# A change to a kernel

A Trainium2 kernel in Tile for eight cores. Each change is traced through the code before it is run; then its result is given, and at the end why.

## The reference

~~~python
import math
import jax, jax.numpy as jnp
from jax import lax
import numpy as np
D_MODEL = 1024
BATCH = 1
SEQ = 256
DEPTH = 2
D_RNN = D_MODEL
RG_HEADS = 4
RG_BLOCK = D_RNN // RG_HEADS
RG_CONV_WIDTH = 4
RG_C = 8.0
D_CONV = D_MODEL
CONV_KERNEL = 31
D_FF = D_MODEL * 7 // 2
N_EXPERTS = 8
TOP_K = 2
D_FF_EXPERT = D_MODEL * 7 // 2
RMS_EPS = 1e-6
LN_EPS = 1e-5
kernel_name = "hybrid_rglru_conformer_moe_trunk"
def rms_norm(x, g):
    x32 = x.astype(jnp.float32)
    y = x32 * lax.rsqrt(jnp.mean(x32 * x32, axis=-1, keepdims=True) + RMS_EPS)
    return (y * g.astype(jnp.float32)).astype(x.dtype)
def layer_norm(x, g, b):
    x32 = x.astype(jnp.float32)
    mu = jnp.mean(x32, axis=-1, keepdims=True)
    xc = x32 - mu
    var = jnp.mean(xc * xc, axis=-1, keepdims=True)
    y = xc * lax.rsqrt(var + LN_EPS) * g.astype(jnp.float32) + b.astype(jnp.float32)
    return y.astype(x.dtype)
def causal_depthwise_conv(x, w, b):
    width, chans = w.shape
    y = lax.conv_general_dilated(
        x, w[:, None, :].astype(x.dtype), window_strides=(1,), padding=[(width - 1, 0)],
        dimension_numbers=("NWC", "WIO", "NWC"), feature_group_count=chans)
    return y + b
def rg_lru(x, gate_a_w, gate_a_b, gate_x_w, gate_x_b, lam):
    bsz, seq, ch = x.shape
    xh = x.reshape(bsz, seq, RG_HEADS, RG_BLOCK)
    r = jax.nn.sigmoid((jnp.einsum("bshi,hij->bshj", xh, gate_a_w) + gate_a_b).astype(jnp.float32))
    i = jax.nn.sigmoid((jnp.einsum("bshi,hij->bshj", xh, gate_x_w) + gate_x_b).astype(jnp.float32))
    r = r.reshape(bsz, seq, ch)
    i = i.reshape(bsz, seq, ch)
    log_a = -RG_C * r * jax.nn.softplus(-lam.astype(jnp.float32))
    a = jnp.exp(log_a)
    mult = jnp.sqrt(-jnp.expm1(2.0 * log_a))
    u = mult * (i * x.astype(jnp.float32))
    def combine(left, right):
        a1, b1 = left
        a2, b2 = right
        return a1 * a2, a2 * b1 + b2
    _, h = lax.associative_scan(combine, (a, u), axis=1)
    return h.astype(x.dtype)
def recurrent_block(h, w_in, conv_w, conv_b, ga_w, ga_b, gx_w, gx_b, lam, w_out):
    proj = jnp.einsum("bsd,dn->bsn", h, w_in)
    y_branch, x_branch = jnp.split(proj, 2, axis=-1)
    y_branch = jax.nn.gelu(y_branch, approximate=True)
    x_branch = causal_depthwise_conv(x_branch, conv_w, conv_b)
    x_branch = rg_lru(x_branch, ga_w, ga_b, gx_w, gx_b, lam)
    return jnp.einsum("bsn,nd->bsd", y_branch * x_branch, w_out)
def conformer_conv_module(h, w_pw1, b_pw1, dw_w, dw_b, ln_g, ln_b, w_pw2, b_pw2):
    u = jnp.einsum("bsd,dn->bsn", h, w_pw1) + b_pw1
    val, gate = jnp.split(u, 2, axis=-1)
    u = val * jax.nn.sigmoid(gate)
    u = causal_depthwise_conv(u, dw_w, dw_b)
    u = layer_norm(u, ln_g, ln_b)
    u = jax.nn.silu(u)
    return jnp.einsum("bsn,nd->bsd", u, w_pw2) + b_pw2
def swiglu(h, w_gate_up, w_down):
    gu = h @ w_gate_up
    g, up = jnp.split(gu, 2, axis=-1)
    return (jax.nn.silu(g) * up) @ w_down
def moe_swiglu(h, router, w_gate_up, w_down):
    bsz, seq, d = h.shape
    hf = h.reshape(bsz * seq, d)
    logits = (hf @ router).astype(jnp.float32)
    vals, idx = lax.top_k(logits, TOP_K)
    weights = jax.nn.softmax(vals, axis=-1)
    gates = jnp.sum(jax.nn.one_hot(idx, N_EXPERTS, dtype=jnp.float32) * weights[..., None], axis=1)
    gates = gates.astype(hf.dtype)
    y = jnp.zeros_like(hf)
    for e in range(N_EXPERTS):
        y = y + gates[:, e:e + 1] * swiglu(hf, w_gate_up[e], w_down[e])
    return y.reshape(bsz, seq, d)
def setup_float32(seed: int = 0) -> dict:
    key = jax.random.key(0)
    ks = jax.random.split(key, 32)
    f32 = jnp.float32
    n_even = (DEPTH + 1) // 2
    n_odd = DEPTH // 2
    def nrm(k, shape, fan_in):
        return jax.random.normal(k, shape, f32) * (fan_in ** -0.5)
    def small(k, shape, scale=0.02):
        return jax.random.normal(k, shape, f32) * scale
    u = jax.random.uniform(ks[11], (n_even, D_RNN), f32, minval=0.9, maxval=0.999)
    rec_lambda = jnp.log(u) - jnp.log1p(-u)
    return {
        "x": jax.random.normal(ks[0], (BATCH, SEQ, D_MODEL), f32),
        "norm_mix": 1.0 + small(ks[1], (DEPTH, D_MODEL)),
        "norm_ffn": 1.0 + small(ks[2], (DEPTH, D_MODEL)),
        "norm_out": 1.0 + small(ks[3], (D_MODEL,)),
        "rec_w_in": nrm(ks[4], (n_even, D_MODEL, 2 * D_RNN), D_MODEL),
        "rec_conv_w": nrm(ks[5], (n_even, RG_CONV_WIDTH, D_RNN), RG_CONV_WIDTH),
        "rec_conv_b": small(ks[6], (n_even, D_RNN)),
        "rec_gate_a_w": nrm(ks[7], (n_even, RG_HEADS, RG_BLOCK, RG_BLOCK), RG_BLOCK),
        "rec_gate_a_b": small(ks[8], (n_even, RG_HEADS, RG_BLOCK)),
        "rec_gate_x_w": nrm(ks[9], (n_even, RG_HEADS, RG_BLOCK, RG_BLOCK), RG_BLOCK),
        "rec_gate_x_b": small(ks[10], (n_even, RG_HEADS, RG_BLOCK)),
        "rec_lambda": rec_lambda,
        "rec_w_out": nrm(ks[12], (n_even, D_RNN, D_MODEL), D_RNN),
        "ffn_w_gate_up": nrm(ks[13], (n_even, D_MODEL, 2 * D_FF), D_MODEL),
        "ffn_w_down": nrm(ks[14], (n_even, D_FF, D_MODEL), D_FF),
        "cnv_w_pw1": nrm(ks[15], (n_odd, D_MODEL, 2 * D_CONV), D_MODEL),
        "cnv_b_pw1": small(ks[16], (n_odd, 2 * D_CONV)),
        "cnv_dw_w": nrm(ks[17], (n_odd, CONV_KERNEL, D_CONV), CONV_KERNEL),
        "cnv_dw_b": small(ks[18], (n_odd, D_CONV)),
        "cnv_ln_g": 1.0 + small(ks[19], (n_odd, D_CONV)),
        "cnv_ln_b": small(ks[20], (n_odd, D_CONV)),
        "cnv_w_pw2": nrm(ks[21], (n_odd, D_CONV, D_MODEL), D_CONV),
        "cnv_b_pw2": small(ks[22], (n_odd, D_MODEL)),
        "moe_router": nrm(ks[23], (n_odd, D_MODEL, N_EXPERTS), D_MODEL),
        "moe_w_gate_up": nrm(ks[24], (n_odd, N_EXPERTS, D_MODEL, 2 * D_FF_EXPERT), D_MODEL),
        "moe_w_down": nrm(ks[25], (n_odd, N_EXPERTS, D_FF_EXPERT, D_MODEL), D_FF_EXPERT),
    }
def reference_float32(x, norm_mix, norm_ffn, norm_out, rec_w_in, rec_conv_w, rec_conv_b,
              rec_gate_a_w, rec_gate_a_b, rec_gate_x_w, rec_gate_x_b, rec_lambda, rec_w_out,
              ffn_w_gate_up, ffn_w_down, cnv_w_pw1, cnv_b_pw1, cnv_dw_w, cnv_dw_b,
              cnv_ln_g, cnv_ln_b, cnv_w_pw2, cnv_b_pw2, moe_router, moe_w_gate_up, moe_w_down):
    h = x
    for layer in range(DEPTH):
        j = layer // 2
        if layer % 2 == 0:
            h = h + recurrent_block(rms_norm(h, norm_mix[layer]), rec_w_in[j], rec_conv_w[j],
                                    rec_conv_b[j], rec_gate_a_w[j], rec_gate_a_b[j],
                                    rec_gate_x_w[j], rec_gate_x_b[j], rec_lambda[j], rec_w_out[j])
            h = h + swiglu(rms_norm(h, norm_ffn[layer]), ffn_w_gate_up[j], ffn_w_down[j])
        else:
            h = h + conformer_conv_module(rms_norm(h, norm_mix[layer]), cnv_w_pw1[j], cnv_b_pw1[j],
                                          cnv_dw_w[j], cnv_dw_b[j], cnv_ln_g[j], cnv_ln_b[j],
                                          cnv_w_pw2[j], cnv_b_pw2[j])
            h = h + moe_swiglu(rms_norm(h, norm_ffn[layer]), moe_router[j], moe_w_gate_up[j],
                               moe_w_down[j])
    return rms_norm(h, norm_out)
_drawn_inputs = setup_float32
def setup_float32(seed=0):
    import zlib
    import numpy as np
    out = dict(_drawn_inputs(seed))
    spreads = {}
    factors = {'norm_out': 27.07,
     'rec_gate_a_b': 8.0,
     'rec_gate_x_b': 8.0,
     'cnv_ln_b': 2.967,
     'cnv_b_pw1': 3.46,
     'cnv_dw_b': 2.718,
     'cnv_ln_g': 2.818}
    for name, (base, spread) in spreads.items():
        noise = np.random.default_rng([zlib.crc32(name.encode()), seed]).standard_normal(out[name].shape)
        drawn = base * np.exp(spread * noise) if base else spread * noise
        out[name] = __import__('jax').numpy.asarray(drawn.astype(out[name].dtype))
    for name, factor in factors.items():
        out[name] = (out[name] * factor).astype(out[name].dtype)
    return out
def setup_inputs():
    return {k: jnp.asarray(v).astype(jnp.bfloat16) for k, v in setup_float32(0).items()}
def reference(**inputs):
    out = reference_float32(**{k: v.astype(jnp.float32) for k, v in inputs.items()})
    return jax.tree.map(lambda v: v.astype(jnp.bfloat16), out)
~~~

## The kernel

This version passes the check below.

~~~python
import concourse.bass as bass
import concourse.tile as tile
from concourse import mybir, masks
BF = mybir.dt.bfloat16
FH = mybir.dt.float16
F32 = mybir.dt.float32
U32 = mybir.dt.uint32
I32 = mybir.dt.int32
A = mybir.AluOpType
ACT = mybir.ActivationFunctionType
ET = mybir.EngineType
PSUM = bass.MemoryType.PSUM
EIGHT = ("core_a", "core_b", "hbm")
HEAD = ("core_a", "core_b")
GROUPS = [list(range(8))]
P = 128
T = 256
CAP = 128
CAPS = (64, 72, 80, 88, 96, 104, 112, 120, 128)
FE = 3584
RMS_EPS = 1e-6
LN_EPS = 1e-5
def input_shard_spec():
    return {
        "rec_gate_a_w": (None, HEAD, None, "hbm"),
        "rec_gate_x_w": (None, HEAD, None, "hbm"),
        "rec_gate_a_b": (None, HEAD, "hbm"),
        "rec_gate_x_b": (None, HEAD, "hbm"),
        "rec_conv_w": (None, None, HEAD),
        "rec_conv_b": (None, HEAD),
        "rec_lambda": (None, EIGHT),
        "rec_w_out": (None, None, EIGHT),
        "ffn_w_down": (None, EIGHT, None),
        "cnv_dw_w": (None, None, EIGHT),
        "cnv_dw_b": (None, EIGHT),
        "moe_w_gate_up": (None, EIGHT, None, None),
        "moe_w_down": (None, EIGHT, None, None),
    }
def kernel(tc, ins, outs):
    with tc.manual_schedule(engines={ET.PE, ET.DVE, ET.Activation, ET.Pool, ET.SP}):
        body(tc, ins, outs)
def body(tc, ins, outs):
    nc = tc.nc
    out = outs[0]
    V, G, S, PE, SP = nc.vector, nc.gpsimd, nc.scalar, nc.tensor, nc.sync
    def exchange(dst, src, repeat=None, rearrange=None):
        with tc.collective(replica_groups=GROUPS, shared_outs=[dst], sems=1) as cc:
            (recv,) = cc.sems
            inc = cc.remote_dma_broadcast_einops(dst, src, remote_sem=recv, repeat=repeat, rearrange=rearrange)
            cc.wait_inc(recv, inc, acquire=[dst])
    def exchange_stats(dst, src, sdst, ssrc):
        with tc.collective(replica_groups=GROUPS, shared_outs=[dst, sdst], sems=2) as cc:
            r0, r1 = cc.sems
            i0 = cc.remote_dma_broadcast_einops(dst, src, remote_sem=r0, repeat="R p f -> S p R f")
            i1 = cc.remote_dma_broadcast_einops(sdst, ssrc(), remote_sem=r1, repeat="R p f -> S p R f")
            cc.wait_inc(r0, i0, acquire=[dst])
            cc.wait_inc(r1, i1, acquire=[sdst])
    def load(out, in_, after=None):
        d = SP.dma_start(out=out, in_=in_)
        if after is not None:
            tc.add_manual_dep(d.ins, after.ins.name, mybir.DependencyInfo(mybir.DependencyClass.Sync, mybir.DependencyReason.DATA), reason="pace")
        return d
    with (
        tc.tile_pool(name="persist", bufs=1) as pool,
        tc.tile_pool(name="work", bufs=1) as work,
        tc.tile_pool(name="region", bufs=1) as region,
        tc.tile_pool(name="psum", bufs=1, space=PSUM) as psum,
    ):
        def ps(tag, dt=F32, n=512):
            return psum.tile([P, n], dt, name="ps_" + tag, tag=tag)
        def at(offset, shape, dt, name):
            return region.tile(shape, dt, name=name, tag=name, offset=offset)
        def slot(tag, shape, dt, name):
            return work.tile(shape, dt, name=name, tag=tag)
        xs = slot("slot0", [P, 2, 1024], BF, "xs")
        for k in range(2):
            load(xs[:, k, :], ins["x"][0, k * P:(k + 1) * P, :])
        pid = nc.partition_id()
        own = pid % 2
        rown = at(72704, [16, P], BF, "rown")
        rowa = at(72704 + 256, [13, P], BF, "rowa")
        S.dma_start(out=rown[:], in_=ins["norm_mix"].rearrange("l (k p) -> (l k) p", p=P))
        ident = work.tile([P, P], BF, name="ident")
        masks.make_identity(nc, ident[:])
        for i in range(2):
            S.dma_start(out=rowa[4 * i:4 * i + 4, :], in_=ins["rec_conv_w"][0][:, i * P:i * P + P])
        G.dma_start(out=rowa[8:10, :], in_=ins["rec_conv_b"][0].rearrange("(k p) -> k p", p=P))
        G.dma_start(out=rowa[10:11, :], in_=ins["rec_gate_a_b"][0])
        G.dma_start(out=rowa[11:12, :], in_=ins["rec_gate_x_b"][0])
        G.dma_start(out=rowa[12:13, :], in_=ins["rec_lambda"][:, :])
        rowb = at(72704 + 512, [68, P], BF, "rowb")
        w_in = ins["rec_w_in"][0].rearrange("(k p) n -> p k n", p=P)
        wx = at(0, [P, 8, T], BF, "wx")
        load(wx[:], w_in[:, :, bass.ds((pid // 2) * T + 1024, T)])
        wy = at(4096, [P, 8, P], BF, "wy")
        load(wy[:], w_in[:, :, bass.ds(pid * P, P)])
        gw = at(22528, [P, 2, 2, P], BF, "gw")
        for g, nm in enumerate(("rec_gate_a_w", "rec_gate_x_w")):
            load(gw[:, g], ins[nm][0, 0].rearrange("(k p) n -> p k n", p=P))
        xo = at(23552, [P, 2, P], BF, "xo")
        load(xo[:], ins["x"][0].rearrange("(k p) n -> p k n", p=P)[:, :, bass.ds(pid * P, P)])
        wout = at(20480, [P, 8, P], BF, "wout")
        load(wout[:], ins["rec_w_out"][0].rearrange("(k p) n -> p k n", p=P))
        load(rowb[0:2, :], ins["cnv_b_pw1"][0].rearrange("(h n) -> h n", h=2)[:, bass.ds(pid * P, P)])
        load(rowb[33:34, :], ins["cnv_dw_b"][:, :])
        load(rowb[66:67, :], ins["cnv_b_pw2"][:, bass.ds(pid * P, P)])
        load(rowb[67:68, :], ins["norm_ffn"][1:2, bass.ds(pid * P, P)])
        fgu = at(6144, [P, 8, 2, 448], BF, "fgu")
        fsrc = ins["ffn_w_gate_up"][0].rearrange("(k p) n -> p k n", p=P)
        for h in range(2):
            load(fgu[:, :, h, :], fsrc[:, :, bass.ds(pid * 448 + FE * h, 448)])
        rt = work.tile([P, 8], BF, name="rt")
        load(rt[:], ins["moe_router"][0, bass.ds(pid * P, P), :])
        gsrc = ins["moe_w_gate_up"][0, 0].rearrange("(k p) (h n) -> p k h n", p=P, h=2)
        dsrc = ins["moe_w_down"][0, 0].rearrange("(k p) n -> p k n", p=P)
        gu = [None] * 7
        wd = [None] * 7
        bulk = []
        for b in range(7):
            bulk += [("g", b, h, q) for q in range(4) for h in range(2)]
            if b:
                bulk += [("d", b - 1, 0, q) for q in range(4)]
        bulk += [("d", 6, 0, q) for q in range(4)]
        def load_bulk(n, after=None):
            for _ in range(n):
                kind, b, h, q = bulk.pop(0)
                if kind == "g":
                    if gu[b] is None:
                        gu[b] = pool.tile([P, 8, 2, 512], BF, name="gu%d" % b) if b < 6 else at(0, [P, 8, 2, 512], BF, "gu6")
                    load(gu[b][:, 2 * q:2 * q + 2, h, :], gsrc[:, 2 * q:2 * q + 2, h, b * 512:b * 512 + 512], after)
                else:
                    if wd[b] is None:
                        wd[b] = at((24576, 32768, 40960, 49152, 57344, 65536, 16384)[b], [P, 4, 1024], BF, "wd%d" % b)
                    load(wd[b][:, q, :], dsrc[:, 4 * b + q, :], after)
                after = None
        load_bulk(2)
        onesb = work.tile([P, P], BF, name="onesb")
        V.memset(onesb[:], 1.0)
        onesf = work.tile([P, P], F32, name="onesf")
        V.memset(onesf[:], 1.0)
        pw = ps("f")
        for _ in range(11):
            PE.matmul(pw[:, 0:P], lhsT=onesb[:], rhs=onesb[:], start=True, stop=True)
        epsc = work.tile([P, 1], F32, name="epsc")
        V.memset(epsc[:], RMS_EPS)
        mhalf = work.tile([P, 2], F32, name="mhalf")
        V.memset(mhalf[:], -0.5)
        identh = work.tile([P, P], FH, name="identh")
        V.tensor_copy(identh[:], ident[:])
        identf = work.tile([P, P], F32, name="identf")
        V.tensor_copy(identf[:], ident[:])
        ident4 = at(24064, [P, P], BF, "ident4")
        V.tensor_scalar(ident4[:], ident[:], 4.0, None, A.mult)
        upper = work.tile([P, P], BF, name="upper")
        G.affine_select(out=upper[:], in_=onesb[:], pattern=[[1, P]], compare_op=A.is_gt, fill=0.0, base=0, channel_multiplier=-1)
        iota = work.tile([P, CAP], FH, name="iota")
        G.iota(iota[:], [[1, CAP]], base=0, channel_multiplier=0, allow_small_or_imprecise_dtypes=True)
        G.dma_start(out=rowb[2:33, :], in_=ins["cnv_dw_w"][0])
        G.dma_start(out=rowb[34:50, :], in_=ins["norm_ffn"].rearrange("l (k p) -> (l k) p", p=P))
        for i, nm in enumerate(("cnv_ln_g", "cnv_ln_b")):
            G.dma_start(out=rowb[50 + 8 * i:58 + 8 * i, :], in_=ins[nm][0].rearrange("(k p) -> k p", p=P))
        limits = work.tile([1, len(CAPS)], F32, name="limits")
        for i, c in enumerate(CAPS):
            V.memset(limits[:, i:i + 1], float(c))
        invh = work.tile([P, P], FH, name="invh")
        V.memset(invh[:], 1.0 / 1024)
        invb = work.tile([P, P], BF, name="invb")
        V.memset(invb[:], 1.0 / 1024)
        fill = work.tile([P, T], BF, name="fill")
        V.memset(fill[:], 0.5)
        def warm(n, src=None, tag="f"):
            pw = ps(tag)
            src = fill[:] if src is None else src
            for _ in range(n):
                PE.matmul(pw[:, 0:T], lhsT=onesb[:] if src.dtype == BF else identh[:], rhs=src, start=True, stop=True)
        def rstd(dst, src, n, eps):
            V.tensor_scalar(dst, src, 1.0 / n, eps, A.mult, A.add)
            np_, w = dst.shape
            G.tensor_tensor(dst, dst, mhalf[:np_, :w], A.pow)
        def spread_diag(r2):
            dd = slot("dd", [P, 2, P], F32, "dd")
            for t in range(2):
                V.tensor_scalar(dd[:, t, :], identf[:], r2[:, t:t + 1], None, A.mult)
            return dd
        def spread(r2, name, o=None, dd=None):
            if dd is None:
                dd = spread_diag(r2)
            pb = ps("m")
            for t in range(2):
                PE.matmul(pb[:, t * P:t * P + P], lhsT=onesf[:], rhs=dd[:, t, :], start=True, stop=True)
            if o is None:
                return pb
            rb = at(o, [P, T], F32, "rb" + name)
            S.copy(rb[:], pb[:, 0:T])
            return (pb, rb) if name == "b" else rb
        veca = work.tile([P, 29], F32, name="veca")
        pv = ps("y0", BF, 1024)
        ss = work.tile([P, 2], F32, name="ss")
        rs = work.tile([P, 2], F32, name="rs")
        col = work.tile([P, 12], F32, name="col")
        junk = slot("slot4", [P, 2, 1024], BF, "junk")
        for t in range(2):
            S.activation(junk[:, t, :], xs[:, t, :], ACT.Square, accum_out=ss[:, t:t + 1])
        xT = slot("slot3", [P, 8, T], FH, "xT")
        pxs = [ps("g", BF, 1024), ps("u", BF, 1024)]
        for t in range(2):
            for k in range(8):
                PE.transpose(pxs[k // 4][:, (k % 4) * T + t * P:(k % 4) * T + t * P + P], xs[:, t, k * P:k * P + P], ident[:])
            if t == 0:
                PE.transpose(pv[:, 0:16], rown[:], ident[:16, :16])
                V.tensor_copy(veca[:, 13:29], pv[:, 0:16])
                for _ in range(4):
                    PE.matmul(pw[:, 0:P], lhsT=onesb[:], rhs=onesb[:], start=True, stop=True)
        pv1 = ps("y1", BF, 1024)
        def gain(k):
            src = pxs[k // 4][:, (k % 4) * T:(k % 4) * T + T]
            if k >= 4:
                S.activation(xT[:, k, :], src, ACT.Copy, scale=veca[:, 13 + k:14 + k])
            else:
                V.tensor_scalar(xT[:, k, :], src, veca[:, 13 + k:14 + k], None, A.mult)
        for k in range(8):
            gain(k)
            if k == 1:
                rstd(rs[:], ss[:], 1024, RMS_EPS)
        px0, px1, py = ps("g2"), ps("u2"), ps("f")
        for k in (0, 4, 1, 5, 2, 6, 3, 7):
            if k == 1:
                PE.transpose(pv1[:, 0:13], rowa[:], ident[:13, :13])
            PE.matmul(px0[:, 0:T], lhsT=wx[:, k, 0:P], rhs=xT[:, k, :], start=(k == 0), stop=(k == 7))
            PE.matmul(px1[:, 0:T], lhsT=wx[:, k, P:T], rhs=xT[:, k, :], start=(k == 0), stop=(k == 7))
        V.tensor_copy(veca[:, 0:13], pv1[:, 0:13])
        V.scalar_tensor_tensor(col[:, 0:1], veca[:, 12:13], -1.0, veca[:, 12:13], A.mult, A.min)
        dgr = at(38912, [P, 8, P], BF, "dgr")
        for i in range(4, 8):
            G.tensor_scalar(dgr[:, i, :], ident[:], veca[:, i:i + 1], None, A.mult)
        rb0 = spread(rs, "x")
        for k in range(8):
            PE.matmul(py[:, 0:T], lhsT=wy[:, k, :], rhs=xT[:, k, :], start=(k == 0), stop=(k == 7))
        for i in range(4):
            V.tensor_scalar(dgr[:, i, :], ident[:], veca[:, i:i + 1], None, A.mult)
        xpad = at(24576, [P, 2, T + 3], FH, "xpad")
        V.memset(xpad[:, :, 0:3], 0.0)
        px0s = at(26656, [P, T], F32, "px0s")
        V.tensor_copy(px0s[:], px0[:, 0:T])
        rbs = at(65536, [P, T], F32, "rbs")
        S.activation(col[:, 1:2], col[:, 0:1], ACT.Exp)
        S.activation(col[:, 2:3], col[:, 1:2], ACT.Ln, bias=1.0)
        S.copy(rbs[:], rb0[:, 0:T])
        S.activation(col[:, 11:12], col[:, 0:1], ACT.Exp)
        V.tensor_tensor(xpad[:, 0, 3:], px0s[:], rb0[:, 0:T], A.mult)
        V.tensor_tensor(xpad[:, 1, 3:], px1[:, 0:T], rbs[:], A.mult)
        yv = at(27680, [P, T], F32, "yv")
        V.tensor_tensor(yv[:], py[:, 0:T], rbs[:], A.mult)
        V.tensor_scalar(col[:, 3:4], veca[:, 12:13], -1.0, 0.0, A.mult, A.max)
        V.tensor_scalar(col[:, 8:10], veca[:, 10:12], 0.5, None, A.mult)
        y2 = at(28704, [P, T], F32, "y2")
        S.activation(y2[:], yv[:], ACT.Square, scale=0.044715 ** 0.5)
        pc = [ps("g"), ps("y0")]
        for h in range(2):
            for j in range(4):
                PE.matmul(pc[h][:, 0:T], lhsT=dgr[:, 4 * h + j, :], rhs=xpad[:, h, j:j + T], start=(j == 0), stop=(j == 3))
        xc = at(25632, [P, 2, T], FH, "xc")
        V.tensor_scalar(xc[:, 0, :], pc[0][:, 0:T], veca[:, 8:9], None, A.add)
        V.scalar_tensor_tensor(y2[:], y2[:], 1.0, yv[:], A.add, A.mult)
        S.activation(xc[:, 1, :], pc[1][:, 0:T], ACT.Identity, bias=veca[:, 9:10])
        pgr, pgi = ps("u"), ps("g2")
        for g, dst in ((0, pgr), (1, pgi)):
            for k in range(2):
                PE.matmul(dst[:, 0:T], lhsT=gw[:, g, k, :], rhs=xc[:, k, :], start=(k == 0), stop=(k == 1))
        V.tensor_tensor(col[:, 4:5], col[:, 2:3], col[:, 3:4], A.add)
        V.tensor_scalar(col[:, 6:7], col[:, 4:5], -8.0, None, A.mult)
        ty = at(29728, [P, T], F32, "ty")
        tr = at(30752, [P, 2, T], F32, "tr")
        S.activation(ty[:], y2[:], ACT.Tanh, scale=0.7978845608028654)
        S.activation(tr[:, 0, :], pgr[:, 0:T], ACT.Tanh, scale=0.5, bias=col[:, 8:9])
        S.activation(tr[:, 1, :], pgi[:, 0:T], ACT.Tanh, scale=0.5, bias=col[:, 9:10])
        a2 = at(33824, [P, T], F32, "a2")
        S.activation(a2[:], tr[:, 0, :], ACT.Exp, scale=col[:, 6:7], bias=col[:, 6:7])
        xcf = at(26656, [P, T], F32, "xcf")
        V.tensor_copy(xcf[:], xc[:, bass.ds(own, 1), :].rearrange("p o t -> p (o t)"))
        u = at(35872, [P, T], F32, "u")
        V.scalar_tensor_tensor(u[:], tr[:, 1, :], 1.0, xcf[:], A.add, A.mult)
        ge2 = at(37920, [P, T], F32, "ge2")
        V.scalar_tensor_tensor(ge2[:], ty[:], 1.0, yv[:], A.add, A.mult)
        mu = at(34848, [P, T], F32, "mu")
        S.activation(mu[:], a2[:], ACT.Sqrt, scale=-1.0, bias=1.0)
        av = at(32800, [P, T], F32, "av")
        S.activation(av[:], a2[:], ACT.Sqrt)
        V.tensor_tensor(u[:], u[:], mu[:], A.mult)
        hs = at(36896, [P, T], F32, "hs")
        V.tensor_tensor_scan(hs[:], av[:], u[:], 0.0, A.mult, A.add)
        yh = at(64512, [P, T], FH, "yh")
        V.tensor_tensor(yh[:], hs[:], ge2[:], A.mult)
        S.activation(col[:, 7:8], col[:, 0:1], ACT.Silu)
        yg = slot("slot2", [P, 8, T], FH, "yg")
        exchange(yg[:], yh[:], repeat="R p f -> S p R f")
        vecb = work.tile([P, 68], F32, name="vecb")
        pv2 = ps("m", BF, 1024)
        warm(36)
        PE.transpose(pv2[:, 0:68], rowb[0:68, :], ident[:68, :68])
        V.tensor_copy(vecb[:], pv2[:, 0:68])
        hg = work.tile([P, 1], F32, name="hg")
        V.tensor_scalar(hg[:], vecb[:, 1:2], 0.5, None, A.mult)
        dgc = at(49152, [P, 31, P], BF, "dgc")
        def taps(a, b):
            for j in range(a, b):
                m = V.tensor_scalar(dgc[:, j, :], ident[:], vecb[:, 2 + j:3 + j], 0.5, A.mult, A.mult)
            return m
        m_p1 = taps(0, 3)
        taps(3, 11)
        wh = work.tile([P, 8], F32, name="wh")
        V.tensor_scalar(wh[:], vecb[:, 25:33], 0.5, None, A.mult)
        blk = work.tile([P, P], F32, name="blk")
        b32 = work.tile([P, 32], F32, name="b32")
        V.tensor_reduce(b32[:], identf[:].rearrange("p (i c) -> p c i", i=4), mybir.AxisListType.X, A.add)
        V.tensor_scalar(blk[:].rearrange("p (j c) -> p j c", j=4), b32[:].unsqueeze(1).to_broadcast([P, 4, 32]), 1.0 / 1024, None, A.mult)
        fold = work.tile([P, 48], FH, name="fold")
        V.memset(fold[:], 0.0)
        comb = work.tile([P, 136], FH, name="comb")
        V.memset(comb[:], 0.0)
        with nc.allow_low_precision("exact: zeros and ones"):
            V.tensor_reduce(fold[:, 16:32], identf[:].rearrange("p (r c) -> p c r", r=8), mybir.AxisListType.X, A.add)
        V.tensor_copy(comb[:, 0:128].rearrange("p (t e) -> p t e", e=8)[:, :, 7], fold[:, 16:32])
        warm(12, yh[:])
        ph = ps("m")
        for t in range(2):
            PE.matmul(ph[:, t * P:t * P + P], lhsT=xo[:, t, :], rhs=ident4[:], start=(t == 0), stop=False)
        for k in range(8):
            m = PE.matmul(ph[:, 0:T], lhsT=wout[:, k, :], rhs=yg[:, k, :], start=False, stop=(k == 7))
            if k == 0:
                m_e1 = m
        h1b = at(65536 + 6720, [P, T], FH, "h1b")
        S.activation(h1b[:], ph[:, 0:T], ACT.Copy, scale=0.25)
        h1g = slot("slot0", [P, 8, T], FH, "h1g")
        sg1 = work.tile([P, 8, 2], F32, name="sg1")
        sg2 = work.tile([P, 8, 2], F32, name="sg2")
        pace = []
        def token_squares(src, name):
            def make():
                sq = at(66560 if name == "1" else 67584, [P, T], BF, "sq" + name)
                S.activation(sq[:], src, ACT.Square)
                pst = ps("y0")
                for t in range(2):
                    PE.matmul(pst[:, t:t + 1], lhsT=sq[:, t * P:t * P + P], rhs=onesb[:, 0:1], start=True, stop=True)
                st = work.tile([P, 2], F32, name="st" + name)
                pace.append(V.tensor_copy(st[:], pst[:, 0:2]))
                return st[:]
            return make
        exchange_stats(h1g[:], h1b[:], sg1[:], token_squares(h1b[:], "1"))
        pw1 = at(57344, [P, 2, 8, P], BF, "pw1")
        psrc = ins["cnv_w_pw1"][0].rearrange("(k p) n -> p k n", p=P)
        fdn = at(40960, [P, 4, 1024], BF, "fdn")
        fdsrc = ins["ffn_w_down"][0, 0:384, :].rearrange("(k p) n -> p k n", p=P)
        load(fdn[:, 0, :], fdsrc[:, 0, :], after=m_p1)
        load(fdn[:, 1, :], fdsrc[:, 1, :])
        taps(11, 19)
        warm(14, h1b[:])
        def token_rstd(sg, name):
            r2 = work.tile([P, 2], F32, name="r2" + name)
            V.tensor_reduce(r2[:], sg[:].rearrange("p r t -> p t r"), mybir.AxisListType.X, A.add)
            rstd(r2[:], r2[:], 1024, RMS_EPS)
            return r2
        hn = slot("slot3", [P, 8, T], FH, "hn")
        for k in range(8):
            V.tensor_scalar(hn[:, k, :], h1g[:, k, :], vecb[:, 34 + k:35 + k], None, A.mult)
        r1 = token_rstd(sg1, "a")
        load(fdn[:, 2, :], fdsrc[:, 2, :], after=pace[0])
        load(fdn[0:64, 3, :], ins["ffn_w_down"][0, 384:448, :])
        load(pw1[:, 1], psrc[:, :, bass.ds(pid * P + 1024, P)])
        load(pw1[:, 0], psrc[:, :, bass.ds(pid * P, P)])
        pw2 = at(0, [P, 8, P], BF, "pw2")
        load(pw2[:], ins["cnv_w_pw2"][0].rearrange("(k p) n -> p k n", p=P)[:, :, bass.ds(pid * P, P)])
        g4 = at(22528, [4, T], BF, "g4")
        load(g4[:], ins["norm_out"].rearrange("(j f) -> j f", j=4))
        load_bulk(10)
        pf = [ps("g"), ps("g2"), ps("u"), ps("u2")]
        for i in range(4):
            for k in range(8):
                if i < 3:
                    for h in range(2):
                        PE.matmul(pf[i][:, h * T:h * T + T], lhsT=fgu[:, k, h, i * P:i * P + P], rhs=hn[:, k, :],
                                  start=(k == 0 and h == 0), stop=(k == 7 and h == 1))
                else:
                    for h in range(2):
                        PE.matmul(pf[3][64 * h:64 * h + 64, 0:T], lhsT=fgu[:, k, h, 384:448], rhs=hn[:, k, :], start=(k == 0), stop=(k == 7))
            if i == 0:
                rb1 = spread(r1, "a", 65536)
        taps(19, 23)
        actf = at(61440, [P, 4, T], FH, "actf")
        gs = slot("slot5", [P, 4, T], F32, "gs")
        us = slot("slot2", [P, 4, T], F32, "us")
        pw1g = at(32768, [P, 2, 8, P], FH, "pw1g")
        for i in range(4):
            m = P if i < 3 else 64
            V.tensor_tensor(gs[0:m, i, :], pf[i][0:m, 0:T], rb1[0:m, :], A.mult)
            S.activation(gs[0:m, i, :], gs[0:m, i, :], ACT.Silu)
            usl = pf[i][:, T:2 * T] if i < 3 else pf[3][64:P, 0:T]
            V.tensor_tensor(us[0:m, i, :], usl, rb1[P - m:P, :], A.mult)
            V.tensor_tensor(actf[0:m, i, :], us[0:m, i, :], gs[0:m, i, :], A.mult)
        part = slot("slot4", [P, 8, T], FH, "part")
        pd = [ps("y0"), ps("y1"), ps("g"), ps("g2"), ps("u")]
        fdv = fdn[:].rearrange("p i (m q) -> p i q m", q=8)
        def fdown(q, i):
            m = P if i < 3 else 64
            bk = q // 2 if q < 7 else 4
            w = 2 if bk < 3 else 1
            PE.matmul(pd[bk][:, (q % w) * T:(q % w) * T + T], lhsT=fdv[0:m, i, q], rhs=actf[0:m, i, :],
                      start=(i == 0 and q % w == 0), stop=(i == 3 and q % w == w - 1))
        for i in range(3):
            for q in range(4):
                fdown(q, i)
        for q in range(4):
            fdown(q, 3)
        for i in range(4):
            fdown(4, i)
            fdown(5, i)
        for q in (6, 7):
            for i in range(4):
                fdown(q, i)
        for bk in range(3):
            o = part[:, 2 * bk:2 * bk + 2, :].rearrange("p a b -> p (a b)")
            if bk == 1:
                V.tensor_copy(o, pd[bk][:])
            else:
                S.copy(o, pd[bk][:])
        V.tensor_copy(part[:, 6, :], pd[3][:, 0:T])
        m_p3 = S.copy(part[:, 7, :], pd[4][:, 0:T])
        prt = slot("slot1", [P, 8, T], FH, "prt")
        with tc.collective(replica_groups=GROUPS, shared_outs=[prt[:]], sems=4) as cc:
            incs = [sum(cc.remote_dma_broadcast_einops(prt[:, q, :], part[:, q, :], remote_sem=cc.sems[i], rearrange="R (S t) f -> S (R t) f")
                        for q in (2 * i, 2 * i + 1)) for i in range(4)]
            for i in range(4):
                cc.wait_inc(cc.sems[i], incs[i], acquire=[prt[:, 2 * i:2 * i + 2, :]])
        s4 = at(70208, [4, 4, 32], BF, "s4")
        V.tensor_copy(s4[:], ident[0:4, 0:4].unsqueeze(2).to_broadcast([4, 4, 32]))
        for k in range(8):
            V.tensor_scalar(pw1g[:, :, k, :], pw1[:, :, k, :], veca[:, 21 + k:22 + k], None, A.mult)
        pgg = ps("y0")
        PE.matmul(pgg[:, 0:T], lhsT=s4[:].rearrange("p a b -> p (a b)"), rhs=g4[:], start=True, stop=True)
        gfo = work.tile([P, T], BF, name="gfo")
        S.copy(gfo[:], pgg[:, 0:T])
        ph2 = ps("m")
        PE.matmul(ph2[:, 0:T], lhsT=identh[:], rhs=h1b[:], start=True, stop=False)
        for q in range(8):
            if q == 6:
                warm(2, part[:, 7, :])
            PE.matmul(ph2[:, 0:T], lhsT=comb[:, 7 - q:135 - q], rhs=prt[:, q, :], start=False, stop=(q == 7))
        h2b = at(65536 + 7232, [P, T], FH, "h2b")
        V.tensor_copy(h2b[:], ph2[:, 0:T])
        h2g = slot("slot2", [P, 8, T], FH, "h2g")
        exchange_stats(h2g[:], h2b[:], sg2[:], token_squares(ph2[:, 0:T], "2"))
        load_bulk(1, after=m_p3)
        warm(13, h2b[:])
        r2 = token_rstd(sg2, "b")
        dd2 = spread_diag(r2)
        load_bulk(11, after=pace[1])
        pvg, pvv = ps("g"), ps("u")
        for k in range(8):
            PE.matmul(pvg[:, 0:T], lhsT=pw1g[:, 1, k, :], rhs=h2g[:, k, :], start=(k == 0), stop=(k == 7))
        def pvv_part(ks):
            for k in ks:
                PE.matmul(pvv[:, 0:T], lhsT=pw1g[:, 0, k, :], rhs=h2g[:, k, :], start=(k == 0), stop=(k == 7))
        pvs = at(65536, [P, T], F32, "pvs")
        S.copy(pvs[:], pvg[:, 0:T])
        pvv_part(range(0, 5))
        pb2, rb2 = spread(r2, "b", 66560 + 2048, dd2)
        pvv_part(range(5, 8))
        warm(8)
        tg = at(66560, [P, T], F32, "tg")
        V.tensor_tensor(tg[:], pvs[:], pb2[:, 0:T], A.mult)
        S.activation(tg[:], tg[:], ACT.Tanh, scale=0.5, bias=hg[:])
        tv = slot("slot1", [P, T], F32, "tv")
        V.tensor_tensor(tv[:], pvv[:, 0:T], rb2[:], A.mult)
        V.tensor_scalar(tv[:], tv[:], vecb[:, 0:1], None, A.add)
        up = at(65536 + 4096, [P, 30 + T], FH, "up")
        V.memset(up[:, 0:30], 0.0)
        V.scalar_tensor_tensor(up[:, 30:], tg[:], 1.0, tv[:], A.add, A.mult)
        pcv = ps("y0")
        for j in range(23):
            PE.matmul(pcv[:, 0:T], lhsT=dgc[:, j, :], rhs=up[:, j:j + T], start=(j == 0), stop=False)
        cacc = [at(65536 + 2048 * (1 - i), [P, T], FH, "cacc%d" % i) for i in range(2)]
        for i in range(8):
            tap, acc = up[:, 23 + i:23 + i + T], cacc[i % 2][:]
            if i < 2:
                V.tensor_scalar(acc, tap, wh[:, i:i + 1], None, A.mult)
            else:
                V.scalar_tensor_tensor(acc, tap, wh[:, i:i + 1], acc, A.mult, A.add)
        for i in range(2):
            PE.matmul(pcv[:, 0:T], lhsT=identh[:], rhs=cacc[i][:], start=False, stop=(i == 1))
        uc = at(65024, [P, T], FH, "uc")
        m_uc = S.activation(uc[:], pcv[:, 0:T], ACT.Identity, bias=vecb[:, 33:34])
        ut = work.tile([P, 8, 32], FH, name="ut")
        exchange(ut[:], uc[:].rearrange("p (s t) -> p s t", s=8), rearrange="R p S f -> S p R f")
        load_bulk(5, after=m_uc)
        rtg = work.tile([P, 8], FH, name="rtg")
        V.tensor_scalar(rtg[:], rt[:], vecb[:, 67:68], None, A.mult)
        pidf = work.tile([P, 1], F32, name="pidf")
        V.tensor_copy(pidf[:], iota[:, bass.ds(pid, 1)])
        S.activation(col[:, 8:9], col[:, 11:12], ACT.Sqrt)
        warm(7, uc[:])
        pl, pq = ps("g"), ps("u")
        for k in range(8):
            PE.matmul(pl[:, 0:32], lhsT=invh[:], rhs=ut[:, k, :], start=(k == 0), stop=(k == 7))
        un = at(65536 + 5696, [P, 8, 32], F32, "un")
        V.tensor_tensor(un[:], ut[:], pl[:, 0:32].unsqueeze(1).to_broadcast([P, 8, 32]), A.subtract)
        usq = at(65536 + 4672, [P, 8, 32], BF, "usq")
        S.activation(usq[:], un[:], ACT.Square)
        ug = slot("slot1", [P, 8, 32], F32, "ug")
        V.tensor_tensor(ug[:], un[:], vecb[:, 50:58].unsqueeze(2).to_broadcast([P, 8, 32]), A.mult)
        warm(8)
        for k in range(8):
            PE.matmul(pq[:, 0:32], lhsT=invb[:], rhs=usq[:, k, :], start=(k == 0), stop=(k == 7))
        warm(10)
        vr = work.tile([P, 2, 32], F32, name="vr")
        V.tensor_scalar(vr[:, 0, :], pq[:, 0:32], 1.0, LN_EPS, A.mult, A.add)
        S.activation(vr[:, 0, :], vr[:, 0, :], ACT.Sqrt)
        S.activation(col[:, 9:10], col[:, 0:1], ACT.Silu)
        V.reciprocal(vr[:, 1, :], vr[:, 0, :])
        V.tensor_tensor(ug[:], ug[:], vr[:, 1, :].unsqueeze(1).to_broadcast([P, 8, 32]), A.mult)
        V.tensor_tensor(ug[:], ug[:], vecb[:, 58:66].unsqueeze(2).to_broadcast([P, 8, 32]), A.add)
        sl = work.tile([P, 8, 32], FH, name="sl")
        m_sl = S.activation(sl[:], ug[:], ACT.Silu)
        slg = slot("slot5", [P, 8, T], FH, "slg")
        slf = sl[:].rearrange("p k t -> p (k t)")
        exchange(slg[:], slf, repeat="R p f -> S p R f")
        load_bulk(3, after=m_sl)
        ph3 = [ps("g2"), ps("u2")]
        hx = h2b[:].rearrange("p (s x t) -> p x s t", s=8, x=2)
        for x in range(2):
            PE.matmul(ph3[x][:, 0:P], lhsT=identh[:], rhs=hx[:, x], start=True, stop=False)
        warm(14, slf)
        slx = slg[:].rearrange("p r (k t) -> p r k t", k=8)
        h3c = work.tile([P, 2, P], FH, name="h3c")
        h3s = work.tile([P, 2, P], BF, name="h3s")
        for x in range(2):
            for k in range(8):
                PE.matmul(ph3[x][:, 0:P], lhsT=pw2[:, k, :], rhs=slx[:, :, k, 16 * x:16 * x + 16], start=False, stop=(k == 7))
        bias = vecb[:, 66:67]
        V.tensor_scalar(h3c[:, 0, :], ph3[0][:, 0:P], bias, None, A.add)
        S.activation(h3s[:, 0, :], h3c[:, 0, :], ACT.Square)
        V.tensor_scalar(h3c[:, 1, :], ph3[1][:, 0:P], bias, None, A.add)
        V.tensor_tensor(h3s[:, 1, :], h3c[:, 1, :], h3c[:, 1, :], A.mult)
        plg, ptr = ps("g"), ps("u", FH, 1024)
        for x in range(2):
            PE.matmul(plg[:, 16 * x:16 * x + 8], lhsT=h3c[:, x, :], rhs=rtg[:], start=True, stop=True)
            PE.transpose(ptr[:, x * P:x * P + P], h3c[:, x, :], identh[:])
            PE.matmul(plg[:, 16 * x + 8:16 * x + 9], lhsT=h3s[:, x, :], rhs=onesb[:, 0:1], start=True, stop=True)
        st9 = work.tile([P, 2, 9], F32, name="st9")
        V.tensor_copy(st9[:], plg[:, 0:32].rearrange("p (x c) -> p x c", x=2)[:, :, 0:9])
        h3r = work.tile([P, T], FH, name="h3r")
        m_p7 = S.copy(h3r[:], ptr[:, 0:T])
        ha = slot("slot0", [P, 8, 2, P], FH, "ha")
        haf = ha[:].rearrange("p r x c -> p r (x c)")
        sg9 = work.tile([P, 8, 18], F32, name="sg9")
        with tc.collective(replica_groups=GROUPS, shared_outs=[haf, sg9[:]], sems=2) as cc:
            rg, rh = cc.sems
            ginc = cc.remote_dma_broadcast_einops(sg9[:], st9[:].rearrange("p x c -> p (x c)"), remote_sem=rg, repeat="R p f -> S p R f")
            inc = cc.remote_dma_broadcast_einops(haf, h3r[:], remote_sem=rh, repeat="R p f -> S p R f")
            cc.wait_inc(rg, ginc, acquire=[sg9[:]])
            cc.wait_inc(rh, inc, acquire=[haf])
        load_bulk(len(bulk), after=m_p7)
        ownm = work.tile([P, 1], F32, name="ownm")
        V.tensor_reduce(ownm[:], identf[:, bass.ds(pid * 16, 16)], mybir.AxisListType.X, A.add)
        osel = work.tile([P, 2, 32], FH, name="osel")
        for x in range(2):
            V.tensor_scalar(osel[:, x, :], fold[:, 16 - 16 * x:48 - 16 * x], ownm[:], None, A.mult)
        warm(18, h3r[:])
        lg = work.tile([P, 2, 9], F32, name="lg")
        V.tensor_reduce(lg[:].rearrange("p x c -> p (x c)"), sg9[:].rearrange("p r c -> p c r"), mybir.AxisListType.X, A.add)
        r3 = work.tile([P, 2], F32, name="r3")
        rstd(r3[:], lg[:, :, 8], 1024, RMS_EPS)
        m8 = work.tile([P, 2, 8], F32, name="m8")
        i8 = work.tile([P, 2, 8], U32, name="i8")
        for x in range(2):
            V.max(m8[:, x, :], lg[:, x, 0:8])
        for x in range(2):
            V.max_index(i8[:, x, :], m8[:, x, :], lg[:, x, 0:8])
        eq = work.tile([P, 2, 2], F32, name="eq")
        V.tensor_copy(eq[:], i8[:, :, 0:2])
        V.tensor_scalar(eq[:], eq[:], pidf[:], None, A.is_equal)
        mk = work.tile([P, 2], BF, name="mk")
        V.tensor_tensor(mk[:], eq[:, :, 0], eq[:, :, 1], A.add)
        mr = work.tile([P, 2], F32, name="mr")
        V.tensor_tensor(mr[:], mk[:], r3[:], A.mult)
        df = work.tile([P, 2], F32, name="df")
        V.tensor_tensor(df[:], m8[:, :, 0], m8[:, :, 1], A.subtract)
        V.tensor_tensor(df[:], df[:], r3[:], A.mult)
        S.activation(df[:], df[:], ACT.Tanh, scale=0.5)
        pp = ps("m")
        PE.matmul(pp[:, 0:2], lhsT=upper[:], rhs=mk[:], start=True, stop=False)
        PE.matmul(pp[:, 1:2], lhsT=onesb[:], rhs=mk[:, 0:1], start=False, stop=False)
        for x in range(2):
            PE.matmul(pp[:, 2:3], lhsT=onesb[:], rhs=mk[:, x:x + 1], start=False, stop=(x == 1))
        warm(6)
        pos = work.tile([P, 3], F32, name="pos")
        V.tensor_copy(pos[:], pp[:, 0:3])
        hT = slot("slot3", [P, 8, CAP], FH, "hT")
        sel = work.tile([P, 2, CAP], FH, name="sel")
        selg = work.tile([P, 2, CAP], FH, name="selg")
        def select(dst, scale):
            for x in range(2):
                V.tensor_scalar(dst[:, x, :], iota[:], pos[:, x:x + 1], scale[:, x:x + 1], A.is_equal, A.mult)
        def gather(banks):
            for h in range(2):
                for i in range(2):
                    c = 4 * h + 2 * i
                    pgt = ps(banks[i][h])
                    for kk in range(2):
                        for x in range(2):
                            PE.matmul(pgt[:, kk * CAP:kk * CAP + CAP], lhsT=ha[:, c + kk, x, :], rhs=sel[:, x, :], start=(x == 0), stop=(x == 1))
                    if c:
                        V.tensor_tensor(hT[:, c:c + 2, :], pgt[:, 0:2 * CAP].rearrange("p (a b) -> p a b", a=2),
                                        vecb[:, 42 + c:44 + c].unsqueeze(2).to_broadcast([P, 2, CAP]), A.mult)
                    else:
                        for kk in range(2):
                            S.activation(hT[:, kk, :], pgt[:, kk * CAP:kk * CAP + CAP], ACT.Copy, scale=vecb[:, 42 + kk:43 + kk])
        select(sel, mr)
        over = work.tile([1, len(CAPS)], F32, name="over")
        V.tensor_scalar(over[:], limits[:], pos[0:1, 2:3], None, A.is_lt)
        arm = work.tile([1, 1], I32, name="arm")
        with nc.allow_low_precision("small integer"):
            V.tensor_reduce(arm[:], over[:], mybir.AxisListType.X, A.add)
        gather((("g", "u"), ("f", "m")))
        gm = work.tile([P, 2], F32, name="gm")
        gd = work.tile([P, 2], F32, name="gd")
        V.tensor_tensor(gd[:], eq[:, :, 0], eq[:, :, 1], A.subtract)
        V.tensor_tensor(gd[:], gd[:], df[:], A.mult)
        V.tensor_tensor(gd[:], gd[:], mk[:], A.add)
        V.tensor_scalar(gm[:], gd[:], 0.5, None, A.mult)
        select(selg, gm)
        sgT = work.tile([P, 2, 2, P], FH, name="sgT")
        sgs = slot("slot5", [P, 2, 512], F32, "sgs")
        ye = slot("slot2", [P, 2, 1024], FH, "ye")
        yo = slot("slot4", [P, 2, 1024], FH, "yo")
        am = [work.tile([P, 512], FH, name="am%d" % i) for i in range(2)]
        def act(b, n, o):
            pgb = ps("g2" if b % 2 == 0 else "g")
            pub = ps("u2" if b % 2 == 0 else "u")
            for h, dst in ((0, pgb), (1, pub)):
                for i in range(4):
                    for k in range(8):
                        PE.matmul(dst[:, i * n:i * n + n], lhsT=gu[b][:, k, h, i * P:i * P + P], rhs=hT[:, k, 0:n], start=(k == 0), stop=(k == 7))
            yield
            S.activation(sgs[:, b % 2, 0:4 * n], pgb[:, 0:4 * n], ACT.Silu)
            V.tensor_tensor(am[b % 2][:, 0:4 * n], sgs[:, b % 2, 0:4 * n], pub[:, 0:4 * n], A.mult)
            yield
        def down(yp, b, n, order):
            for i, h in order:
                PE.matmul(yp[h][:], lhsT=am[b % 2][:, i * n:i * n + CAP], rhs=wd[b][:, i, h * 512:h * 512 + 512],
                          start=(b == 0 and i == 0), stop=(b == 6 and i == 3))
        def down_t(yt, b, n):
            for i in range(4):
                for c in range(8):
                    PE.matmul(yt[c // 4][:, (c % 4) * CAP:(c % 4) * CAP + n], lhsT=wd[b][:, i, c * P:c * P + P],
                              rhs=am[b % 2][:, i * (CAP if b == 1 else n):i * (CAP if b == 1 else n) + n],
                              start=(b == 1 and i == 0 and c % 4 == 0), stop=(b == 5 and i == 3 and c % 4 == 3))
        both = [(i, h) for i in range(4) for h in range(2)]
        def head(yp, o):
            V.memset(yo[:, 0, :], 0.0)
            a = act(0, CAP, o)
            next(a)
            psg = ps("f" if o == 0 else "g", FH, 1024)
            for x in range(2):
                PE.transpose(psg[:, x * P:x * P + P], selg[:, x, :], identh[:])
            next(a)
            V.tensor_copy(sgT[:, o, :, :], psg[:, 0:2 * P].rearrange("p (a b) -> p a b", a=2))
            a = act(1, CAP, o)
            next(a)
            down(yp, 0, CAP, both)
            next(a)
        def rest(yp, n, last, o):
            yts = yo[:, 0, :].rearrange("p (c n) -> p c n", c=8)
            for b in range(2, 7):
                a = act(b, n, o)
                next(a)
                if b == 6:
                    next(a)
                down_t(yt, b - 1, n)
                if b < 6:
                    next(a)
            for h, e in ((0, S.copy), (1, V.tensor_copy)):
                e(yts[:, 4 * h:4 * h + 4, 0:n], yt[h][:].rearrange("p (c n) -> p c n", c=4)[:, :, 0:n])
            def turn(h):
                for c in range(4):
                    PE.matmul(yp[h][:, c * P:c * P + P], lhsT=yts[:, 4 * h + c, :], rhs=identh[:], start=False, stop=False)
            down(yp, 6, n, [(0, 0), (0, 1), (1, 0), (1, 1)])
            turn(0)
            turn(1)
            down(yp, 6, n, [(2, 0), (3, 0), (2, 1), (3, 1)])
            S.copy(ye[0:n, o, 0:512], yp[0][0:n, :])
            V.tensor_copy(ye[0:n, o, 512:1024], yp[1][0:n, :])
            if last:
                for x in range(2):
                    for j in range(4):
                        PE.matmul(yt[0][32 * j:32 * j + 32, 0:T], lhsT=osel[:, x, :], rhs=ha[:, 2 * j:2 * j + 2, x, :], start=(x == 0), stop=False)
                scatter(n, o, 0)
                scatter(n, o, 1)
                S.activation(col[:, 8:9], col[:, 11:12], ACT.Sqrt)
        def scatter(n, o, h):
            for x in range(2):
                po = ps(("g", "g2", "u", "u2")[2 * x + h])
                for i in range(o + 1):
                    m = P if i < o else n
                    PE.matmul(po[:], lhsT=sgT[0:m, i, x, :], rhs=ye[0:m, i, h * 512:h * 512 + 512], start=(i == 0), stop=(i == o))
                if x:
                    V.tensor_copy(yo[:, x, h * 512:h * 512 + 512], po[:])
                else:
                    S.copy(yo[:, x, h * 512:h * 512 + 512], po[:])
        dispatch = {e: nc.values_load(arm[0:1, 0:1], engines=[e], min_val=0, max_val=len(CAPS)) for e in (ET.PE, ET.DVE, ET.Activation)}
        hint = tc.switch_hint(dispatch, len(CAPS) + 1, "expert")
        yp = [ps("y0"), ps("y1")]
        head(yp, 0)
        yt = [ps("f"), ps("m")]
        for case in tc.Switch(dispatch, len(CAPS) + 1, hint):
            if case < len(CAPS):
                rest(yp, CAPS[case], True, 0)
            else:
                rest(yp, CAP, False, 0)
                V.tensor_scalar(pos[:], pos[:], -float(CAP), None, A.add)
                select(sel, mr)
                gather((("g", "u"), ("g2", "u2")))
                select(selg, gm)
                head(yp, 1)
                rest(yp, CAP, True, 1)
        yr = slot("slot1", [P, 2, 1024], FH, "yr")
        with tc.collective(replica_groups=GROUPS, shared_outs=[yr[:]], sems=1) as cc:
            (recv,) = cc.sems
            inc = sum(cc.remote_dma_broadcast_einops(yr[:, x, 512 * h:512 * h + 512], yo[:, x, 512 * h:512 * h + 512], remote_sem=recv,
                                                     rearrange="R (S t) f -> S (R t) f") for h in range(2) for x in range(2))
            cc.wait_inc(recv, inc, acquire=[yr[:]])
        pf3 = yt[0]
        for x in range(2):
            for j in range(4):
                PE.matmul(pf3[32 * j:32 * j + 32, 0:T], lhsT=fold[:, 16 - 16 * x:48 - 16 * x], rhs=yr[:, x, j * T:j * T + T], start=False, stop=(x == 1))
        s3 = work.tile([P, 1], F32, name="s3")
        jk = slot("dd", [P, T], F32, "jk")
        S.activation(jk[:], pf3[:, 0:T], ACT.Square, accum_out=s3[:])
        pr = ps("y1")
        PE.matmul(pr[:, 0:1], lhsT=blk[:], rhs=s3[:], start=True, stop=True)
        r4 = work.tile([P, 1], F32, name="r4")
        S.activation(s3[:], pr[:, 0:1], ACT.Sqrt, bias=epsc[:])
        V.reciprocal(r4[:], s3[:])
        of = work.tile([P, T], BF, name="of")
        V.scalar_tensor_tensor(of[:], pf3[:, 0:T], r4[:], gfo[:], A.mult, A.mult)
        oa = slot("slot2", [P, 8, T], BF, "oa")
        with tc.collective(replica_groups=GROUPS, shared_outs=[oa[:]], sems=4) as cc:
            incs = [cc.remote_dma_broadcast_einops(oa[32 * i:32 * i + 32], of[32 * i:32 * i + 32, :], remote_sem=cc.sems[i], repeat="R p f -> S p R f")
                    for i in range(4)]
            for i in range(4):
                cc.wait_inc(cc.sems[i], incs[i], acquire=[oa[32 * i:32 * i + 32]])
        for j in range(4):
            (nc.sync, nc.scalar)[j % 2].dma_start(
                out=out[0].rearrange("(r t) n -> t r n", r=8)[:, :, j * T:j * T + T], in_=oa[32 * j:32 * j + 32, :, :])
~~~

## The check

Each version is built for the chip and then run in the instruction-level simulator with its race detector on. The run must end, and the outputs must be finite and agree with the reference within bounds. A version can fail by a data race, a semaphore race, a deadlock, NaN or inf, wrong values, a read of memory that it has not written, or a refusal by the build. The simulator fills memory that was never written with NaN and refuses most reads of bytes that still belong to an earlier tile. Tile gives a tile its slot at its first write; tiles of one tag take their slots in the order in which the code first writes them, while other ready work may be reordered; a deadlock over slots is found when the kernel is built.

## Change 1, to the kernel above

~~~diff
--- before.py
+++ after.py
@@ -664,12 +664,18 @@
                 PE.transpose(psg[:, x * P:x * P + P], selg[:, x, :], identh[:])
             next(a)
             V.tensor_copy(sgT[:, o, :, :], psg[:, 0:2 * P].rearrange("p (a b) -> p a b", a=2))
-            a = act(1, CAP, o)
-            next(a)
+            pgb, pub = ps("g"), ps("u")
+            for h, dst in ((0, pgb), (1, pub)):
+                for k in range(8):
+                    PE.matmul(dst[:], lhsT=hT[:, k, :], rhs=gu[1][:, k, h, :], start=(k == 0), stop=(k == 7))
+            S.activation(sgs[:, 1, :], pgb[:], ACT.Silu)
+            V.tensor_tensor(am[1][:], sgs[:, 1, :], pub[:], A.mult)
             down(yp, 0, CAP, both)
-            next(a)
         def rest(yp, n, last, o):
             yts = yo[:, 0, :].rearrange("p (c n) -> p c n", c=8)
+            for i in range(4):
+                PE.matmul(yt[0][:, i * n:i * n + n], lhsT=am[1][:, i * P:i * P + P], rhs=identh[:, 0:n], start=True, stop=True)
+            S.copy(am[1][:, 0:4 * n], yt[0][:, 0:4 * n])
             for b in range(2, 7):
                 a = act(b, n, o)
                 next(a)
~~~

### Trace

1. Hunks.
 - `head`: the `act(1, CAP, o)` generator goes. In its place `pgb, pub = ps("g"), ps("u")`, 16 matmuls with `lhsT=hT[:, k, :]`, `rhs=gu[1][:, k, h, :]`, then Silu into `sgs[:, 1, :]` and the product into `am[1][:]`. The `down(yp, 0, CAP, both)` call now follows block 1's activation and product.
 - `rest`: four matmuls of `am[1][:, i * P:i * P + P]` against `identh[:, 0:n]` into `yt[0]` at `i * n`, then `S.copy(am[1][:, 0:4 * n], yt[0][:, 0:4 * n])`.

2. What does the new head compute? `hT[:, k, :]` is [128, 128] FH and `gu[1][:, k, h, :]` is [128, 512] BF, so the output is 128 partitions by 512 fp32, one 2 KiB bank. A matmul is `lhsT.T @ rhs`: rows are token slots, columns are ff units. The old layout was the other way, ff unit on partitions and token slot in columns. k=0 starts, k=3 adds, k=7 stops, one group per bank. Shapes and operand memories are legal; the mixed fp16 and bf16 pairing also stands in `lhsT=gu[b]..., rhs=hT...`.

3. Are the tags safe? For o=0, `psg` takes "f" and `pgb`/`pub` take "g"/"u", whose earlier tiles are the gather's banks, first written and read into `hT` before. For o=1, `psg` takes "g", is read by the `sgT` copy, and the new `pgb` follows it in code order. The old `act(1)` took the same two tags at the same point. No slot cycle arises, since every earlier reader precedes in program order.

4. Does the elementwise part have legal inputs? `V.tensor_tensor(am[1][:], sgs[:, 1, :], pub[:], A.mult)` has one PSUM input and one SBUF input, within the one-PSUM-input limit the Trainium skill's PSUM page gives for VectorE. All 512 columns of `am[1]` are written, and token rows beyond the count are zero because `sel` is zero there. Nothing unwritten is left.

5. The transposes: `am[1]` block i as `lhsT` with `identh[:, 0:n]` gives [ff 128, n slots], written at `yt[0][:, i*n : i*n+n]`. With n=64 the blocks sit at 0, 64, 128, 192; with n=128 at 0, 128, 256, 384. Each has `start=True`; the Trainium skill's PSUM page says that clears bits, not data, so earlier blocks survive. Each block is a single matmul, so nothing is lost.

6. Does `yt[0]` later carry this residue? `down_t` for b=1 has `start=(b == 1 and i == 0 and c % 4 == 0)`: c=0 clears the bank's bits and overwrites, c=1..3 find clear bits and overwrite. That write must follow the S.copy's read, and Tile tracks this dependency. In the o=1 pass the earlier reader of `yt[0]` is `e(yts[...], yt[h]...)`, also tracked. The transposed result overwrites `am[1]` only after all four matmuls have read it, since the copy reads their outputs.

7. Who consumes `am[1]` for block 1? In `rest`, b=2 runs `act(2)` and then `down_t(yt, 1, n)`. Its operand is `am[b % 2][:, i * (CAP if b == 1 else n):i * (CAP if b == 1 else n) + n]`. With b=1 the stride is CAP = 128, whatever n is. The copy packed the blocks at stride n. Do these agree?
 - n=128: i=1 is written at 128 and read at 128. They agree.
 - n=64: i=0 reads 0:64, right. i=1 reads 128:192, where the copy put ff block 2. i=2 reads 256:320, past 4n=256: these columns still hold the token-major product. i=3 reads 384:448, likewise.
 - n=96: i=1 reads 128:224, which is slots 32..95 of block 1 followed by slots 0..31 of block 2. i=3 reads 384:480, all leftover.
 No line in the diff changes that stride.

8. Is a small n reached? `arm` counts the limits below the expert's total, and `CAPS[case]` follows. 256 tokens times two choices over eight experts average 64, so all eight cannot exceed 120. At least one core runs n<128, and most probably do.

9. How large is the effect? On such a core, three of the 28 ff chunks meet the wrong weights or a wrong layout, so roughly a tenth of the expert's sum is replaced by unrelated values. All are finite, and they go through `yts`, `turn` and the scatter into `pf3` with no mask. The error would be a sizable fraction of the expert output, spread over most tokens; the residual dilutes it, but to a few percent or more of the final row.

10. The other reads: b=3 and b=5 overwrite `am[1]` at stride n and are read at n. b=6 reads `am[0]` to at most 3n+128 ≤ 512, written by the head. These hold.

11. Weighing: no race, hang or uninitialised read was found; the stride mismatch in `down_t` for block 1 is certain on every schedule for n<128. The forecast is finite wrong values.

Verdict before the run: it gives wrong values (chance of passing: 4 in 100).

### Result

The version gave wrong values.

~~~text
AssertionError: relative error 8.089020e-02 > 2e-2
assert 0.08089019543340882 < 0.02
~~~

## Why change 1 failed

Another version passed the same check. Against the failing version:

~~~diff
--- before.py
+++ after.py
@@ -652,7 +652,7 @@
             for i in range(4):
                 for c in range(8):
                     PE.matmul(yt[c // 4][:, (c % 4) * CAP:(c % 4) * CAP + n], lhsT=wd[b][:, i, c * P:c * P + P],
-                              rhs=am[b % 2][:, i * (CAP if b == 1 else n):i * (CAP if b == 1 else n) + n],
+                              rhs=am[b % 2][:, i * n:i * n + n],
                               start=(b == 1 and i == 0 and c % 4 == 0), stop=(b == 5 and i == 3 and c % 4 == 3))
         both = [(i, h) for i in range(4) for h in range(2)]
         def head(yp, o):
~~~

The message gives only a relative error, 8.089020e-02 against 2e-2, and names no line; the cause comes from the code. In the original kernel `act(1, CAP, o)` wrote block 1 at stride 128, and `(CAP if b == 1 else n)` in `down_t` read it at that stride.

The change makes the product token-major, transposes it, and packs it with `S.copy(am[1][:, 0:4 * n], yt[0][:, 0:4 * n])`, at stride n. `down_t(yt, 1, n)` still reads at 128. At n=64 the chunks lie at 0, 64, 128, 192. The read for i=1, 128:192, takes chunk 2; i=2 and i=3, 256:320 and 384:448, take leftover token-major columns. These are contracted with the weights for chunks 1, 2 and 3, so three of 28 ff chunks are wrong on that core.

Only n=128 agrees. The routed total is 256 × 2 = 512 over eight experts, so at least one core takes an arm with n at most 120. All bytes read were written, hence a finite error.

The repair's single line, `rhs=am[b % 2][:, i * n:i * n + n]`, reads where the copy wrote. It cures the fault: block 1 is the only one whose stride differed. The deciding rule is the code's own layout. A chip would execute the same addresses and return wrong sums too; that is not run.

The trace in hindsight. Step 7 decided it: the copy's stride n against the stride CAP in `down_t`. Its ranges recount correctly: at n=64, i=1 meets chunk 2 and i=2 reads past column 256; at n=96, 128:224 holds slots 32..95 of chunk 1 and then slots 0..31 of chunk 2, and i=3 starts at 384, where the copy ends.

Step 8's average of 64 and step 9's three of 28 also hold. "Most probably do" in step 8 and "a few percent or more" in step 9 were estimates; the measured 8.1 percent fits the latter, while the core counts stay unprinted. The passing version keeps the same head, transposes and bank reuse, so the doubts of steps 2 to 6 are settled for the simulator on the paths that ran.

To carry over. When a change repacks a tile with a new stride, find every later slice of that tile, including special cases written for the old layout, and compare both strides at a size where they differ, such as n=64 against CAP=128.
